# A change to a kernel

A Trainium2 kernel in Tile. Each change is traced through the code before it is run; then its result is given, and at the end why.

## The inputs

From the reference program:

~~~python
D_MODEL = 1024
BATCH = 1
SEQ = 256
DEPTH = 1
CONV_DIM = D_MODEL
CONV_KERNEL = 31
SSM_EXPAND = 2
SSM_DIM = SSM_EXPAND * D_MODEL
SSM_HEAD_DIM = 64
SSM_HEADS = SSM_DIM // SSM_HEAD_DIM
SSM_GROUPS = 4
SSM_STATE = 128
SSM_CONV = 4
SSM_CHUNK = 128
SSM_BC = 2 * SSM_GROUPS * SSM_STATE
FFN_DIM = 2816
FFN_CONV = 3
DN_ALPHA = (2 * DEPTH) ** 0.25
DN_BETA = (8 * DEPTH) ** -0.25
LN_EPS = 1e-5
RMS_EPS = 1e-5
IN_SIZES = (2 * CONV_DIM, SSM_DIM, SSM_DIM + SSM_BC, SSM_HEADS, D_MODEL, D_MODEL)
IN_DIM = sum(IN_SIZES)
MOBA_HEADS = 8
MOBA_HEAD_DIM = 64
MOBA_BLOCK = 256
MOBA_TOPK = 3
MOBA_Q_CHUNK = 64
DIFF_HEADS = 4
DIFF_HEAD_DIM = 64
ATTN_Q_BLOCK = 128
ROPE_THETA = 10000.0
N_GROUPS = 4
EXPERTS_PER_GROUP = 8
N_EXPERTS = N_GROUPS * EXPERTS_PER_GROUP
EXPERT_TOPK = 2
D_EXPERT = 512
NORM_EPS = 1e-6
NEG_INF = -1e30
MOBA_WIDTH = MOBA_HEADS * MOBA_HEAD_DIM
DIFF_QK_WIDTH = DIFF_HEADS * 2 * DIFF_HEAD_DIM
DIFF_V_WIDTH = DIFF_HEADS * 2 * DIFF_HEAD_DIM
def setup_inputs(seed=0):
    out = dict(first_inputs(seed))
    for name, value in second_inputs(seed + 1).items():
        if name != "x":
            out[name + "_2"] = value
    return out
def setup_inputs(seed=0):
    import zlib
    import numpy as np
    out = dict(_drawn_inputs(seed))
    spreads = {}
    factors = {'conv_dw_b': 6.866,
     'conv_ln_g': 5.606,
     'conv_ln_b': 8.0,
     'ssm_conv_b': 8.0,
     'ssm_d': 8.0,
     'ssm_norm_w': 3.841,
     'ffn_dw_b': 6.535,
     'b_ada_2': 2.769,
     'norm1_g_2': 8.0,
     'lambda_q1_2': 6.506,
     'lambda_k1_2': 5.391,
     'lambda_k2_2': 5.193,
     'diff_subln_g_2': 8.0,
     'norm2_g_2': 4.307,
     'b_group_2': 6.414,
     'b_expert_2': 8.0,
     'final_g_2': 2.947}
    for name, (base, spread) in spreads.items():
        noise = np.random.default_rng([zlib.crc32(name.encode()), seed]).standard_normal(out[name].shape)
        drawn = base * np.exp(spread * noise) if base else spread * noise
        out[name] = jnp.asarray(drawn.astype(out[name].dtype))
    for name, factor in factors.items():
        out[name] = (out[name] * factor).astype(out[name].dtype)
    return out
~~~

## The kernel

This version passes the check below. Parts that the changes do not touch are left out, as marked.

~~~python
import math
from contextlib import ExitStack
import numpy as np
import concourse.bass as bass
import concourse.tile as tile
from concourse import mybir
from concourse._compat import with_exitstack
from concourse.masks import make_identity
F32 = mybir.dt.float32
F32R = mybir.dt.float32r
BF16 = mybir.dt.bfloat16
U32 = mybir.dt.uint32
I32 = mybir.dt.int32
AF = mybir.ActivationFunctionType
ALU = mybir.AluOpType
AX = mybir.AxisListType
PSUM = bass.MemoryType.PSUM
P = 128
T = 256
D = 1024
KD = 8
NH = 32
NE = 32
CAP = 64
UNIT = 2048
HALF = 1024
HL = 4
RING, RINGX, RINGA, RINGC, RINGB = 5, 8, 2, 2, 2
FFN = 2816
CK = 31
LN_EPS = 1e-5
RMS_EPS = 1e-5
NORM_EPS = 1e-6
ALPHA = 2.0 ** 0.25
# ... lines 35 to 41 stand in the diff
    def chan(name, src, col, n, kt=8):
        step = min(n, UNIT // kt)
        for j in range(n // step):
            u.append((f"{name}{j}", src, 0, kt, col + step * j, step))
    def tok(name, src, col, kt):
        for k in range(0, kt, 4):
            u.append((f"{name}_{k // 4}", src, k, min(4, kt - k), col, 512))
    for j in range(4):
        chan(f"glu{j}a", "w_in", 256 * j, 256)
        chan(f"glu{j}g", "w_in", 1024 + 256 * j, 256)
    xb = 4096
    for g in range(4):
        u.append((f"bc{g}", "w_in", 0, 8, (xb + 2048 + 128 * g, xb + 2560 + 128 * g), 256))
        chan(f"xs{g}", "w_in", xb + 512 * g, 512)
        tok(f"z{g}", "w_in", 2048 + 512 * g, 8)
    chan("ga", "w_in", 7200, 1024)
    chan("gb", "w_in", 8224, 1024)
    chan("ws", "w_ssm_out", 0, 1024, 16)
    chan("wc", "w_conv_out", 0, 1024)
    for n in range(2):
        tok(f"wo{n}", "w_o", 512 * n, 8)
    for n in range(12):
# ... lines 64 to 79 left out
OFFSET = {}
# ... lines 81 to 112 left out
def layout(inp):
# ... lines 114 to 121 left out
    ex = np.empty((NE, 3, 2, P, UNIT), np.float32)
    for i, n in enumerate(("w_gate_2", "w_up_2")):
        ex[:, i] = sq[n].reshape(NE, 2, 4, P, 512).transpose(0, 1, 3, 2, 4).reshape(NE, 2, P, UNIT)
    ex[:, 2] = sq["w_down_2"].reshape(NE, 4, P, 2, 512).transpose(0, 3, 2, 1, 4).reshape(NE, 2, P, UNIT)
    out["experts"] = ex.reshape(-1)
    for key, group in (("pp", PP), ("pp2", PP2)):
        cols = []
        for n, width in group:
            v = sq[n]
            if n in ("conv_dw_w", "ssm_conv_w", "ffn_dw_w"):
                v = v.reshape(v.shape[0], -1, P).transpose(2, 1, 0).reshape(P, width)
            else:
                v = v.reshape(width, P).T
            cols.append(v)
        out[key] = np.ascontiguousarray(np.concatenate(cols, axis=1))
    out["rs"] = np.concatenate([sq[n].reshape(-1) for n, _ in RS])[None]
    out["rows"] = np.stack([sq[n].reshape(-1) for n in ROWS])
    out["final_g"] = np.ascontiguousarray(sq["final_g_2"].reshape(8, P).T)
    inv = (1.0 / (np.float32(10000.0) ** (np.arange(0, 64, 2, dtype=np.float32) / np.float32(64)))).astype(np.float32)
    ang = np.arange(T, dtype=np.float32)[:, None] * inv[None, :]
    c, s = np.cos(ang).astype(np.float32), np.sin(ang).astype(np.float32)
    out["rope"] = np.concatenate([c, c, -s, s], axis=1)
    return out
class Act:
# ... lines 146 to 156 stand in the diff
    V, S, G, PE = nc.vector, nc.scalar, nc.gpsimd, nc.tensor
    const = ctx.enter_context(tc.tile_pool(name="const", bufs=1, reuse_waits="tile"))
    ring = ctx.enter_context(tc.tile_pool(name="ring", bufs=RING, reuse_waits="tile"))
    tmp = ctx.enter_context(tc.tile_pool(name="tmp", bufs=2, reuse_waits="tile"))
    mm = ctx.enter_context(tc.tile_pool(name="mm", bufs=4, space=PSUM))
    sm = ctx.enter_context(tc.tile_pool(name="sm", bufs=2, space=PSUM))
    ss = ctx.enter_context(tc.tile_pool(name="ss", bufs=2, space=PSUM))
    ehl = ctx.enter_context(ExitStack())
    hl = ehl.enter_context(tc.tile_pool(name="hl", bufs=HL, reuse_waits="tile"))
    dense = ctx.enter_context(ExitStack())
    dcon = dense.enter_context(tc.tile_pool(name="dcon", bufs=1, reuse_waits="tile"))
    def after(ins):
        return tc.issue_after(ins) if ins is not None else ExitStack()
    def bank(pool, name):
        return pool.tile([P, 512], F32, tag="b", name=name)
    def stream(name):
        if name in ready:
            return ready[name][0], name
        off, kt, n = OFFSET[name]
        w = ring.tile([P, UNIT], F32, tag="w", name=f"w_{name}")
        src = I["stream"][off:off + P * kt * n].rearrange("(p m) -> p m", p=P)
        nc.sync.dma_start(w[:, :kt * n], src)
# ... lines 179 to 182 left out
    res = const.tile([P, 2, D], F32, name="res")
# ... lines 184 to 195 left out
    def row(name, pool):
        r = pool.tile([P, D], F32, tag="row", name=f"r_{name}", bufs=2)
        i = ROWS.index(name)
        nc.sync.dma_start(r, I["rows"][i:i + 1, :].to_broadcast([P, D]))
        return r
    def rsqrt(out, in_, scale, eps):
        n = out.free_size()
        first = V.tensor_scalar(out, in_, scale, eps, op0=ALU.mult, op1=ALU.add).ins
# ... lines 204 to 208 left out
    def mode_of(name):
        return modes.get(name, 3)
    sg_pool = dense.enter_context(tc.tile_pool(name="sg", bufs=2, reuse_waits="tile"))
    ada_pool = sg_pool
    def split(h, l, f):
        a = S.activation(h, f, AF.Copy)
        return a.ins, V.tensor_tensor(l, f, h.bitcast(F32), op=ALU.subtract).ins
    def split_act(a, kt, step=4):
        for k in range(0, kt, step):
            s = slice(k, min(kt, k + step))
# ... lines 219 to 221 left out
    def passes(w, name):
        if name in ready:
            return ready.pop(name)[1]
# ... lines 225 to 234 left out
        for i, (ks, cs) in enumerate(cuts):
# ... lines 236 to 238 left out
            got.append((ks, cs, [("h", h), ("l", h), ("h", l)]))
# ... lines 240 to 247 left out
    def gemm_chan(names, x, pool=mm, between={}):
        c, banks, put, last = 0, [], None, None
        for name in names:
            w, _ = stream(name)
            ps_ = passes(w, name)
            for i in range(w.shape[2] // P):
                if c % 2 == 0:
                    banks.append(bank(pool, f"ps_{name}_{i}").rearrange("p (c t) -> p c t", c=2))
                o = banks[-1][:, c % 2, :]
                if c in between:
                    with after(last):
# ... lines 259 to 261 left out
                for j, (k, part, wp) in enumerate(m):
                    with after(put):
                        last = PE.matmul(o, wp, getattr(x, part)[:, k, :],
                                         start=(j == 0), stop=(j == len(m) - 1)).ins
        return banks
    def gemm_tok(name, x, ktot, pool=mm, early=0):
# ... lines 268 to 274 left out
        for u in range(0, ktot, 4):
            w, nm = stream(f"{name}_{u // 4}")
            us.append((u, w.shape[1], passes(w, nm)))
# ... lines 278 to 286 left out
    def to_chan(src, evac, name, kt=8):
        for k in range(0, kt, 2):
            b = bank(sm, f"tr_{name}_{k}").rearrange("p (c t) -> p c t", c=2)
            for c in range(2):
                for t in range(2):
                    m = PE.transpose(b[:, c, t * P:(t + 1) * P], src(t, k + c), ident).ins
            evac(k, b)
        return m
    def affine_split(a, scale, bias, name):
        def evac(k, ps_):
            f = a.f[:, k:k + 2] if a.f is not None else sg_pool.tile([P, 2, T], F32, tag="sg", name=f"f_{name}{k}")
            for c in range(2):
                if k % 4:
                    a.last = V.tensor_scalar(f[:, c, :], ps_[:, c, :], scale(k + c), bias(k + c), op0=ALU.mult, op1=ALU.add).ins
                else:
                    a.act = S.activation(f[:, c, :], ps_[:, c, :], AF.Identity, scale=scale(k + c), bias=bias(k + c)).ins
# ... lines 303 to 306 left out
    def mean_rstd(x, name, eps=LN_EPS):
# ... lines 308 to 313 left out
        rstd.append(rsqrt(r, mv[:, 1:2], 1.0, eps))
        return mv[:, 0:1], r
    def norm_rows(xn, src, t, name, kind, eps=LN_EPS):
        x = src[:, t, :]
# ... lines 318 to 327 left out
        rstd.append(rsqrt(r, s2, 1.0 / D, NORM_EPS))
# ... lines 329 to 331 left out
    def affine_rows(dst, src, g, b, eng):
        for t in range(2):
            eng.tensor_tensor(dst[:, t, :], src[:, t, :], g, op=ALU.mult)
            eng.tensor_tensor(dst[:, t, :], dst[:, t, :], b, op=ALU.add)
    def chan4(x, t, k, name):
        b = bank(sm, f"tr_{name}_{t}{k}").rearrange("p (c t) -> p c t", c=4)
        for c in range(4):
            last = PE.transpose(b[:, c, :], x[:, t, (k + c) * P:(k + c + 1) * P], ident).ins
        return b, last
    def to_chan_split(x, a, scale, bias, name, banks, after):
        for t in range(2):
            tok = slice(t * P, (t + 1) * P)
            for k in range(0, 8, 4):
                b = banks[k // 4][0] if t == 0 else chan4(x, t, k, name)[0]
                f = a.f[:, k:k + 4, tok]
                for c in range(4):
                    if (k == 0) == (t == 0):
                        V.tensor_scalar(f[:, c, :], b[:, c, :], scale(k + c), bias(k + c), op0=ALU.mult, op1=ALU.add)
                    else:
                        with tc.issue_after(after):
                            S.activation(f[:, c, :], b[:, c, :], AF.Identity, scale=scale(k + c), bias=bias(k + c))
                a.act, a.last = split(a.h[:, k:k + 4, tok], a.l[:, k:k + 4, tok], f)
    def scale_bias(dst, src, scale, bias):
        S.activation(dst, src, AF.Identity, scale=scale, bias=bias)
# ... lines 356 to 360 left out
    def load_ada(n, w):
        for i, v in enumerate(w):
            off = OFFSET[f"ada{n}_{i}"][0]
            nc.sync.dma_start(v, I["stream"][off:off + P * UNIT].rearrange("(p m) -> p m", p=P))
            ready[f"ada{n}_{i}"] = (v.rearrange("p (k n) -> p k n", k=4), None)
    pending = []
    def step(n=1):
        for _ in range(n):
            pending.pop(0)()
# ... lines 370 to 374 left out
    def ada(n, pool=mm):
# ... lines 376 to 381 left out
        def evac():
            got.append(ada_pool.tile([P, 512], F32, tag="ada", name=f"sb_ada{n}", bufs=1))
            S.activation(got[0], ps_, AF.Copy)
        pending.append(evac)
        pending.append(lambda: total(n, got[0]))
    def ada_v(n):
        a = ada_pool.tile([P, 512], F32, tag="adv", name=f"sb_ada{n}", bufs=1)
        for i in range(2):
            w, _ = stream(f"ada{n}_{i}")
            for q in range(4):
                c = silu_c[:, 4 * i + q:4 * i + q + 1]
                if i + q:
                    V.scalar_tensor_tensor(a, w[:, q, :], c, a, op0=ALU.mult, op1=ALU.add)
                else:
                    V.tensor_scalar(a, w[:, q, :], c, None, op0=ALU.mult)
        return lambda: total(n, a)
    def mod_rows(col, pool, name):
        got = []
        for h in range(2):
            b = bank(pool, f"mr_{name}{h}")
            for c in range(4):
                PE.matmul(b[:, c * P:(c + 1) * P], col[:, 4 * h + c:4 * h + c + 1].to_broadcast([P, P]), ident,
# ... lines 404 to 417 stand in the diff
            w = rings[which].tile([P, UNIT], F32, tag="w", name=f"we_{e}_{i}")
            off = (6 * e + i) * P * UNIT
            src = I["experts"][off:off + P * UNIT].rearrange("(p m) -> p m", p=P)
            step_ = UNIT // 4 if e == NE - 1 and i > 2 else UNIT
# ... lines 422 to 428 stand in the diff
        hT = act(b1, 8, "hT")
        vpad = b1.tile([P, 8, T + CK - 1], F32, tag="vpad", name="vpad")
        cacc = b1.tile([P, 8, T], F32, tag="cacc", name="cacc")
        b1.tile([P, 8], F32, name="line1")
        ynT = Act(b1.tile([P, 16, T], F32, tag="ynT", name="ynT"))
        gate = {n: b1.tile([P, 8, T], F32, name=f"gate_{n}") for n in ("ga", "gb")}
        acs = b1.tile([P, T], BF16, name="acs")
        nacs = b1.tile([P, 2, 32], F32, name="nacs")
        dt = b1.tile([P, 2, 32], F32, name="dt")
        a_ = b1.tile([P, 2, 32], F32, name="a_")
        dec = b1.tile([P, 2, 32], F32, name="dec")
        with tc.tile_pool(name="pre", bufs=1, reuse_waits="tile") as pre:
            w_dt = pre.tile([P, 8, 32], F32, name="w_dt")
            x_sb = pre.tile([P, 2, D], F32, name="x_sb")
            nc.sync.dma_start(x_sb[:, 0, :], I["x"][0:P, :])
            nc.sync.dma_start(x_sb[:, 1, :], I["x"][P:T, :])
            nc.sync.dma_start(pp, I["pp"])
            xn0 = pre.tile([P, 2, D], F32, name="xn0")
            hT.f = pre.tile([P, 8, T], F32, name="hTf")
            for t in range(2):
                norm_rows(xn0, x_sb, t, "in", "ln")
# ... lines 450 to 473 left out
                slots = const.tile([P, CAP], F32, name="slots")
# ... lines 475 to 479 left out
            for j in range(4):
                with after(evacs[0] if j == 0 else None), after(evacs[1] if j == 0 else None):
# ... lines 482 to 485 left out
                if j == 1:
                    nc.sync.dma_start(w_dt, I["w_dt"])
                    nc.sync.dma_start(rs, I["rs"].to_broadcast([P, NRS]))
                    nc.sync.dma_start(pp2, I["pp2"])
# ... lines 490 to 536 left out
            rest = pre.tile([P, T], F32, name="rest")
            V.tensor_copy(acs[:96], pcs[:96, :T])
            for i in (1, 2):
                q = [slice(32 * j, 32 * j + 32) for j in range(i, 3)]
                for r in q:
                    V.tensor_tensor(rest[r], pcs[r, :T] if i == 1 else rest[r], acs[r], op=ALU.subtract)
                for r in q:
                    V.tensor_copy(acs[r], rest[r])
# ... lines 545 to 557 left out
        with tc.tile_pool(name="grp", bufs=1, reuse_waits="tile") as grp:
# ... lines 559 to 573 left out
            def ssd_core(g):
                bcT, xsT, zs = ssd.pop(g)
                h8 = slice(8 * g, 8 * g + 8)
# ... lines 577 to 600 left out
                for c in range(2):
                    tok = slice(c * P, (c + 1) * P)
# ... lines 603 to 607 left out
                    for q in range(2):
# ... lines 609 to 618 left out
                        ems.append(em)
# ... lines 620 to 658 left out
        rw = erw.enter_context(tc.tile_pool(name="rw", bufs=1, reuse_waits="tile", side="right"))
        late = e1.enter_context(tc.tile_pool(name="late", bufs=1, reuse_waits="tile"))
# ... lines 661 to 678 left out
        both = [P, 2, T]
# ... lines 680 to 684 left out
        for i in range(0, 8, 2):
            V.scalar_tensor_tensor(cacc[:, i:i + 2, :], b[:, None, :T].to_broadcast(both), -1.0 / D, cacc[:, i:i + 2, :],
# ... lines 687 to 694 left out
        rsqrt(crs, b[:, 0:2], 1.0 / D, LN_EPS)
# ... lines 696 to 698 left out
        rrow = b[:, None, :T].to_broadcast(both)
# ... lines 700 to 707 left out
        for n, i in ((4, "h"), (5, "l")):
            w = late.tile([P, 2, UNIT], F32, tag=f"ynT_{i}", name=f"w_ada{n}")
# ... lines 710 to 728 left out
    with ExitStack() as e2:
        b2 = e2.enter_context(tc.tile_pool(name="b2", bufs=1, reuse_waits="tile"))
        xn1 = b2.tile([P, 2, D], F32, tag="xn1", name="xn1")
# ... lines 732 to 736 left out
        with tc.issue_after(first.ins), tc.issue_after(h1T.last):
# ... lines 738 to 740 left out
        w_ada = [b2.tile([P, UNIT], F32, name=f"w_ada{i}") for i in range(3)]
# ... lines 742 to 745 left out
        for j in range(11):
# ... lines 747 to 750 left out
            if j == 2:
# ... lines 752 to 755 left out
                load_ada(7, (w_ada[2], b2.tile([P, UNIT], F32, tag="xn1", name="w_ada3")))
            cv = []
            for b, ps_ in enumerate(banks):
# ... lines 759 to 765 left out
                cv.append(o)
# ... lines 767 to 769 left out
        load_ada(8, [b2.tile([P, UNIT], F32, tag=i, name=f"w_ada8{i}") for i in ("ah", "al")])
# ... lines 771 to 779 left out
        xr = ring.tile([P, UNIT], F32, tag="w", name="xr").rearrange("p (t c) -> p t c", t=2)
        for t in range(2):
# ... lines 782 to 786 left out
            squared = norm_rows(xr, res, t, "n1", "rms")[1].ins
            if t == 0:
                u0 = [chan4(xr, t, k, "u") for k in (0, 4)]
# ... lines 790 to 793 left out
    with ExitStack() as e3:
        dense.close()
        b3o = e3.enter_context(tc.tile_pool(name="b3o", bufs=1, reuse_waits="tile"))
        for t in ("km", "vm", "qm", "kd"):
            b3o.tile([P, 4, T], F32, tag=t, name=f"{t}_")
        sg_pool = e3.enter_context(tc.tile_pool(name="sg2", bufs=2, reuse_waits="tile"))
        ec = e3.enter_context(ExitStack())
        dcon = ec.enter_context(tc.tile_pool(name="dcon2", bufs=1, reuse_waits="tile"))
# ... lines 802 to 808 left out
        eo = e3.enter_context(ExitStack())
        b3 = eo.enter_context(tc.tile_pool(name="b3", bufs=1, reuse_waits="tile"))
        eu = eo.enter_context(ExitStack())
        erw.close()
        rings["ringx"] = ctx.enter_context(tc.tile_pool(name="ringx", bufs=RINGX, reuse_waits="tile", side="right"))
        b3u = eu.enter_context(tc.tile_pool(name="b3u", bufs=1, reuse_waits="tile", side="right"))
        uT = act(b3u, 8, "uT", f=b3.tile([P, 8, T], F32, tag="gate_gm", name="uTf"))
        b3u.tile([P, 16], F32, name="line3")
        nc.sync.dma_start(rope, I["rope"].rearrange("(t p) c -> p t c", p=P))
        ob = RSO["b_group_2"]
        nc.sync.dma_start(rs, I["rs"][:, ob:ob + 36].to_broadcast([P, 36]))
        nc.sync.dma_start(w_rt, I["w_route"])
        to_chan_split(xr, uT, lambda k: s1[:, k:k + 1], lambda k: mod[:, k:k + 1], "u", u0, squared)
# ... lines 822 to 828 left out
        att = eu.enter_context(tc.tile_pool(name="att", bufs=1, reuse_waits="tile"))
        erot = eu.enter_context(ExitStack())
        rot = erot.enter_context(tc.tile_pool(name="rot", bufs=1, reuse_waits="tile"))
# ... lines 832 to 854 left out
        def softmax_parts(qT, kT, i, name):
# ... lines 856 to 858 left out
            for h in range(2):
                with after(m):
                    m = PE.matmul(banks[h][:, :3 * P], ident_b, mask_b.rearrange("p a b -> p (a b)"), start=True, stop=False).ins
            for q, k, b in ((slice(0, P), slice(0, P), slice(0, P)), (slice(P, T), slice(0, T), slice(P, 3 * P))):
                for h in range(2):
                    r = slice(64 * h, 64 * h + 64)
                    with after(m):
                        m = PE.matmul(banks[h][:, b], qT[r, i, q], kT[r, i, k], start=False, stop=(b.start > 0)).ins
            for h in range(2):
# ... lines 868 to 876 left out
                got.append((pr, sm_))
# ... lines 878 to 885 left out
        halves = (slice(0, P), slice(P, 384))
        def gates(n):
            for j in range(4):
                (ps_,) = gemm_chan([f"{n}{j}"], uT)
                S.activation(gate2[n][:, 2 * j:2 * j + 2, :], ps_, AF.Tanh, scale=0.5)
                if n == "gm" or j < 2:
                    prefetch(1)
# ... lines 893 to 908 left out
        prefetch(2)
        erot.close()
        sof = eu.enter_context(tc.tile_pool(name="sof", bufs=1, reuse_waits="tile"))
        omT = act(b3o, 4, "omT", tags=("km", "vm"), f=qmT)
        for i in range(4):
            parts = softmax_parts(qmT, kmT, i, "m")
            pts = []
            for h, (pr, r) in enumerate(parts):
                for q in range(2):
                    V.tensor_scalar(pr[:, halves[q]], pr[:, halves[q]], r[:, q:q + 1], None, op0=ALU.mult)
                pts.append(transposed(pr, f"m{i}{h}"))
            po = bank(ss, f"om{i}")
            m = None
            for t in range(2):
                for h in (1, 0):
                    c = slice(128 * i + 64 * h, 128 * i + 64 * h + 64)
                    with after(m):
                        m = PE.matmul(po[64 * h:64 * h + 64, t * P:T], vm[:, t, c], pts[h][:, t * T:T + t * P], start=(t == 0), stop=(t == 1)).ins
# ... lines 927 to 933 left out
        for i in range(4):
# ... lines 935 to 942 left out
            c = slice(128 * i, 128 * i + 128)
# ... lines 944 to 959 left out
        eu.close()
# ... lines 961 to 963 left out
        moe = ctx.enter_context(tc.tile_pool(name="moe", bufs=1, reuse_waits="tile", side="right"))
        rings["ringa"] = ctx.enter_context(tc.tile_pool(name="ringa", bufs=RINGA, reuse_waits="tile", side="right"))
        def osb(name):
            return moe.tile([P, 2, 512], F32, tag="osb", name=name)
        def small(name, shape, dt=F32):
            return moe.tile([P, *shape], dt, name=name)
# ... lines 970 to 976 left out
        g1 = osb("g1")
        g2 = moe.tile([P, 2, 512], F32, name="g2")
        for h, b in enumerate(mod_rows(mod[:, 16:24], sm, "g1")):
            S.activation(g1[:, h], b, AF.Copy)
        s2 = moe.tile([P, 8], F32, name="s2")
        V.tensor_scalar(s2, mod[:, 32:40], 1.0, None, op0=ALU.add)
        V.tensor_tensor(s2, s2, par("norm2_g_2", 0, 8), op=ALU.mult)
        rq = moe.tile([P, 2, 4], F32, name="rq")
        wr = moe.tile([P, 8, 36], F32, name="wr")
        V.tensor_tensor(wr, w_rt, s2[:, :, None].to_broadcast([P, 8, 36]), op=ALU.mult)
        shs = moe.tile([P, 36], F32, name="shs")
# ... lines 988 to 992 left out
        lgb = moe.tile([P, 36], F32, name="lgb")
        V.tensor_tensor(lgb, shw[:, :36], rs, op=ALU.add)
        prefetch(RINGA)
        mgT = Act(None, *(Halves(*(b3o.tile([P, 4, T], F32R, tag=t, name=f"mgT_{t}") for t in tags))
                          for tags in (("km", "qm"), ("vm", "kd"))))
        for j, ps_ in enumerate(gemm_chan(units("pd", 2), odT)):
# ... lines 999 to 1001 left out
            h, l = (x.parts[j // 2][:, 2 * (j % 2):2 * (j % 2) + 2] for x in (mgT.h, mgT.l))
            S.activation(h, gm, AF.Copy, scale=0.5)
            V.scalar_tensor_tensor(l, gm, 0.5, h.bitcast(F32), op0=ALU.mult, op1=ALU.subtract)
        eo.close()
        ec.close()
        rings["ringc"] = ctx.enter_context(tc.tile_pool(name="ringc", bufs=RINGC, reuse_waits="tile", side="right"))
        rt = e3.enter_context(tc.tile_pool(name="rt", bufs=1, reuse_waits="tile"))
        flat = g2.rearrange("p a b -> p (a b)")
        used = [0]
        def temp(name, shape, dt=F32):
# ... lines 1012 to 1017 left out
            return x if len(shape) == 1 else x.rearrange("p (%s) -> p %s" % (("a b", "a b") if len(shape) == 2 else ("a b c", "a b c")), **dict(zip("abc", shape)))
        squares = moe.tile([P, 1024], F32, tag="obl", name="squares")
# ... lines 1020 to 1025 left out
        def rows(t, c0, n, part, ps_, order_=None):
            c = slice(c0, c0 + n)
# ... lines 1028 to 1030 left out
            with after(order_):
                S.activation(squares[:, c], res[:, t, c], AF.Square, scale=D ** -0.5, accum_out=rq[:, t, part:part + 1])
        def turned(t, k0, n, eng):
            b = bank((sm, ss)[t], f"tr_x2_{t}{k0}")
            for k in range(n):
                m = PE.transpose(b[:, k * P:(k + 1) * P], res[:, t, (k0 + k) * P:(k0 + k + 1) * P], ident).ins
# ... lines 1037 to 1039 left out
            else:
                copies.append(S.activation(x, b[:, :n * P], AF.Copy).ins)
            return m
        def logits(t, k0, n):
            for k in range(k0, k0 + n):
                m = PE.matmul(plg[t][:, :36], xT[t][:, k * P:(k + 1) * P], wr[:, k, :], start=(k == 0), stop=(k == 7)).ins
# ... lines 1046 to 1053 left out
        def factor(t, parts):
            r = r2[:, t:t + 1]
            if parts > 2:
# ... lines 1057 to 1059 left out
        def choose(t):
# ... lines 1061 to 1071 left out
            found.append((gm, em, ep, oh1))
            return V.scalar_tensor_tensor(selb[:, t], slots[:, :32], ep[:, 0:1], oh1, op0=ALU.is_equal, op1=ALU.add).ins
        def number(t):
            m = PE.matmul(ppos[:, 32 * t:32 * t + 32], before_b, selb[:, t], start=True, stop=(t == 0)).ins
            if t:
                m = PE.matmul(ppos[:, 32:64], ones_b, selb[:, 0], start=False, stop=True).ins
# ... lines 1078 to 1087 left out
        def wu1(b, part):
# ... lines 1089 to 1093 left out
            return i.ins
        def after_all(m, *steps):
            for f, *a in steps:
                with after(m):
                    m = f(*a)
            return m
        m = after_all(None, (wu1, 0, 0), (turned, 0, 0, 4, S), (wu1, 1, 0), (wu1, 2, 0), (turned, 1, 0, 4, S),
                      (wu1, 0, 1), (logits, 0, 0, 4), (wu1, 1, 1), (wu1, 2, 1), (logits, 1, 0, 4),
                      (wu1, 0, 2), (wu1, 0, 3))
        rows(0, 512, 512, 1, pw[0][0])
        factor(0, 2)
        m = after_all(m, (wu1, 1, 2), (wu1, 1, 3), (wu1, 2, 2), (turned, 0, 4, 4, S))
        rows(1, 512, 256, 1, pw[1][0][:, :256], copies[-1])
        m = after_all(m, (wu1, 2, 3))
        rows(1, 768, 256, 2, pw[2][0][:, :256])
        m = after_all(m, (logits, 0, 4, 4), (turned, 1, 4, 2, S), (turned, 1, 6, 2, S), (logits, 1, 4, 2))
        chosen = choose(0)
        ppos = bank(sm, "ppos")
        factor(1, 3)
        m = after_all(m, (logits, 1, 6, 2))
        with after(chosen):
            choose(1)
        prefetch(RINGC + 1)
    ehl.close()
# ... lines 1118 to 1123 stand in the diff
        for h in range(2):
            for i, x in enumerate(parts):
                for t in range(2):
                    for k in range(4):
                        m = PE.matmul(xb[h][:, k * P:(k + 1) * P], x(t, 4 * h + k), oh[:, t].rearrange("p e c -> p (e c)"),
                                      start=(i == t == k == 0), stop=(i == len(parts) - 1 and t == 1 and k == 3)).ins
        return xb, m
    def place(dst, p, t, w=None):
        for e in range(2):
            q = slice(2 * p + e, 2 * p + e + 1)
            if w:
                i = V.tensor_scalar(dst[:, t, e], far, pos[:, t, q], w(q), op0=ALU.is_equal, op1=ALU.mult)
            else:
                i = V.tensor_scalar(dst[:, t, e], far, pos[:, t, q], None, op0=ALU.is_equal)
        return i.ins
    spreads = []
    def spread(p, xb):
        xg = moe2.tile([P, 8, P], F32, tag="xg", name=f"xg{p}")
        for k in range(8):
            src = xb[k // 4][:, (k % 4) * P:(k % 4 + 1) * P]
            if k < 4:
                scale_bias(xg[:, k, :], src, s2[:, k:k + 1], mod[:, 24 + k:25 + k])
            else:
                spreads.append(V.tensor_scalar(xg[:, k, :], src, s2[:, k:k + 1], mod[:, 24 + k:25 + k], op0=ALU.mult, op1=ALU.add).ins)
# ... lines 1148 to 1151 left out
    def residual(t, h):
        return PE.matmul(acc[t][h], ident, res[:, t, h * 512:(h + 1) * 512], start=True, stop=False).ins
    def first_gather(t, h):
        for k in range(4):
            m = PE.matmul(xb0[h][:, k * P:(k + 1) * P], res[:, t, (4 * h + k) * P:(4 * h + k + 1) * P],
                          oh0[:, t].rearrange("p e c -> p (e c)"), start=(t == k == 0), stop=(t == 1 and k == 3)).ins
# ... lines 1158 to 1162 left out
    first = after_all(m, (residual, 1, 1), (first_gather, 0, 1), (first_gather, 1, 0), (first_gather, 1, 1))
    def weights():
        for t, (gm, em, ep, oh1) in enumerate(found):
            ng, gs, w, gx = temp(f"ng{t}", [2]), temp(f"gs{t}", [1]), temp(f"w{t}", [2]), temp(f"gx{t}", [4])
            oh0_ = temp(f"oh0{t}", [32])
            V.tensor_scalar(oh0_, slots[:, :32], ep[:, 0:1], None, op0=ALU.is_equal)
            V.tensor_scalar(ng[:, 0:1], gm[:, 0:1], -1.0, None, op0=ALU.mult)
            V.tensor_scalar(ng[:, 1:2], em[:, 0:1], -1.0, None, op0=ALU.mult)
            S.activation(gx, lgg[:, t, 0:4], AF.Exp, bias=ng[:, 0:1], accum_out=gs)
            S.activation(w[:, 1:2], em[:, 1:2], AF.Exp, bias=ng[:, 1:2])
            V.tensor_scalar(w[:, 0:1], w[:, 1:2], 1.0, gs, op0=ALU.add, op1=ALU.mult)
            V.reciprocal(w[:, 0:1], w[:, 0:1])
            V.tensor_tensor(w[:, 1:2], w[:, 1:2], w[:, 0:1], op=ALU.mult)
            V.tensor_scalar(wte[:, t], oh0_, w[:, 0:1], None, op0=ALU.mult)
            V.scalar_tensor_tensor(wte[:, t], oh1, w[:, 1:2], wte[:, t], op0=ALU.mult, op1=ALU.add)
        PE.matmul(ppos[:, 64:96], ones_b, selb[:, 0], start=True, stop=False)
        PE.matmul(ppos[:, 64:96], ones_b, selb[:, 1], start=False, stop=True)
        cmax = temp("cmax", [1])
        V.tensor_reduce(cmax, ppos[:, 64:96], axis=AX.X, op=ALU.max)
        V.tensor_copy(cmax_i, cmax)
        V.scalar_tensor_tensor(wover, pos, CAP - 1024.0, wte, op0=ALU.is_ge, op1=ALU.mult)
# ... lines 1184 to 1194 stand in the diff
    def every_expert():
# ... lines 1196 to 1202 stand in the diff
            for c in range(2):
                for t in range(2):
                    PE.transpose(b[:, c, t * P:(t + 1) * P], xr[:, t, (k + c) * P:(k + c + 1) * P], ident)
                scale_bias(hT2[:, k + c, :], b[:, c, :], s2[:, k + c:k + c + 1], mod[:, 24 + k + c:25 + k + c])
        over = ring.tile([P, UNIT], F32, tag="w", name="over")
        hd, ob, dg = over[:, :512], over[:, 1024:1536], over[:, 1536:1536 + P]
        hdT = over[:, 512:1024].rearrange("p (f c) -> p f c", f=4)
        ecount = moe.tile([P, 1], F32, name="ecount")
        V.memset(ecount, 0.0)
        with tc.For_i(0, NE, 1) as e:
            msk = over[:, 1664:1664 + 2 * NE].rearrange("p (t e) -> p t e", t=2)
            wcol = moe.tile([P, 2], F32, name="wcol")
            V.tensor_scalar(msk, slots[:, None, :NE].to_broadcast([P, 2, NE]), ecount, None, op0=ALU.is_equal)
            V.tensor_tensor(msk, msk, wover, op=ALU.mult)
            V.tensor_reduce(wcol, msk, axis=AX.X, op=ALU.add)
            V.tensor_scalar(ecount, ecount, 1.0, None, op0=ALU.add)
            def unit(i, t):
                u = ring.tile([P, UNIT], F32, tag="w", name=f"wo_{i}{t}")
                nc.sync.dma_start(u, I["experts"][bass.ds(e * (6 * P * UNIT) + i * (P * UNIT), P * UNIT)].rearrange("(p m) -> p m", p=P))
                return u.rearrange("p (k n) -> p k n", k=4)
            for t in range(2):
                pgu = [bank(sm, f"og{t}{i}") for i in range(2)]
                for i in range(4):
                    u = unit(i, t)
                    for k in range(4):
                        PE.matmul(pgu[i // 2], hT2[:, 4 * (i % 2) + k, t * P:(t + 1) * P], u[:, k, :],
                                  start=(i % 2 == 0 and k == 0), stop=(i % 2 == 1 and k == 3))
                S.activation(hd, pgu[0], AF.Silu)
                V.tensor_tensor(hd, hd, pgu[1], op=ALU.mult)
                b = bank(ss, f"oht{t}")
                for f in range(4):
                    PE.transpose(b[:, f * P:(f + 1) * P], hd[:, f * P:(f + 1) * P], ident)
                S.activation(hdT, b.rearrange("p (f c) -> p f c", f=4), AF.Copy)
                V.tensor_scalar(dg, ident, wcol[:, t:t + 1], None, op0=ALU.mult)
                for h in range(2):
                    u = unit(4 + h, t)
                    pd = bank(sm, f"opd{t}{h}")
                    for f in range(4):
                        PE.matmul(pd, hdT[:, f, :], u[:, f, :], start=(f == 0), stop=(f == 3))
                    V.tensor_tensor(ob, pd, g2[:, h, :], op=ALU.mult)
                    PE.matmul(acc[t][h], dg, ob, start=False, stop=False)
    def g2_rows():
# ... lines 1245 to 1256 stand in the diff
            for t in range(2):
                b = (half[t][:, :D], half[t][:, D:], part3[:, t])[i]
                S.activation(b, rest[t], AF.Copy)
                if i < 2:
                    V.tensor_tensor(rest[t], rest[t], b, op=ALU.subtract)
    waiting = None
    done = None
    def add_up(cm, obs, hs=(0, 1), stop=False):
        for h in hs:
            for i, o in enumerate(obs):
# ... lines 1267 to 1277 stand in the diff
            for i in loads:
                read.enter_context(after(i.ins))
        ow = moe2.tile([P, 2, 2, CAP], F32, tag="ow", name=f"ow{p}")
        for t in range(2):
            place(ow, p, t, lambda q: wte[:, t, q])
        owf = ow.rearrange("p t e c -> p t (e c)")
        pgu = [bank(sm, f"pg{p}"), bank(sm, f"pu{p}")]
        def gate_up(j):
            for i in (2 * j, 2 * j + 1):
                for k in range(4):
                    for e in range(2):
                        m = PE.matmul(pgu[j][64 * e:64 * e + 64, :], xg[:, 4 * (i % 2) + k, 64 * e:64 * e + 64], w[i][e][:, k, :],
                                      start=(i % 2 == 0 and k == 0), stop=(i % 2 == 1 and k == 3))
            return m.ins
        def places():
# ... lines 1293 to 1307 stand in the diff
            with after(m):
# ... lines 1309 to 1316 stand in the diff
        with after(m):
            if waiting and not last:
                m = add_up(*waiting)
        with after(m):
            b = bank(ss, f"ht{p}")
            hdT = hdt(f"hdT{p}")
            for f in range(4):
                m = PE.transpose(b[:, f * P:(f + 1) * P], hd[:, f * P:(f + 1) * P], ident).ins
                if last and f % 2:
                    c = slice(f - 1, f + 1)
                    S.activation(hdT[:, c], b.rearrange("p (f c) -> p f c", f=4)[:, c], AF.Copy)
            if not last:
                S.activation(hdT, b.rearrange("p (f c) -> p f c", f=4), AF.Copy)
        if not last:
            oh = moe2.tile([P, 2, 2, CAP], BF16, tag="oh", name=f"oh{p + 1}")
            for t in range(2):
                with after(placed if p == 0 else None):
                    place(oh, p + 1, t)
            with after(m):
                xb, m = gather(p + 1, oh, parts)
                xg = spread(p + 1, xb)
        if not last:
            with after(m):
                wpl, cm, m = places()
# ... lines 1341 to 1350 stand in the diff
        obs = [moe.tile([P, 2, 512], F32R, tag=t, name=f"{t}{p}") for t in ("osb", "obl")]
        halves2 = [slice(0, T), slice(T, 2 * T)]
        if last:
            o1 = ring.tile([P, 512], F32, tag="w", name="o1")
        def down(h):
            pd = bank(sm, f"pd{p}{h}")
            for f in range(4):
                for e in range(2):
                    m = PE.matmul(pd[64 * e:64 * e + 64, :], hdT[:, f, 64 * e:64 * e + 64], w[4 + h][e][:, f, :],
                                  start=(f == 0), stop=(f == 3))
            o = o1 if last and h else hid(f"ob{p}{h}")
            for c in halves2 if last and h else (slice(0, 512),):
                V.scalar_tensor_tensor(o[:, c], pd[:, c], wpl, g2[:, h, c], op0=ALU.mult, op1=ALU.mult)
            if not (last and h):
                split(obs[0][:, h, :], obs[1][:, h, :], o)
            return m.ins
        with after(m):
            done = down(0)
        with after(done):
            done = down(1)
        if last:
            with after(done):
                done = add_up(cm, obs, (0,), True)
            with after(done):
                for t in range(2):
                    for j in range(2):
                        c = slice(j * T, (j + 1) * T)
                        PE.matmul(acc[t][1][:, c], cm.bitcast(F32)[:, t * P:(t + 1) * P], o1[:, c], start=False, stop=(j == 1))
        else:
# ... lines 1380 to 1386 stand in the diff
    for t in range(2):
        S.activation(y[:, t, :512], acc[t][0], AF.Square, scale=D ** -0.5, accum_out=q[:, t, 0:1])
        V.tensor_scalar(q[:, t, 0:1], q[:, t, 0:1], NORM_EPS, None, op0=ALU.add)
        V.tensor_tensor(yg[:, t, 0], acc[t][0], fgr[:, 0], op=ALU.mult)
    rr = [moe.tile([P, 1], F32, name=f"fr{t}") for t in range(2)]
    sums = []
    for t, r in enumerate(rr):
        squared = S.activation(y[:, t, 512:], acc[t][1], AF.Square, scale=D ** -0.5, accum_out=q[:, t, 1:2]).ins
        sums.append(V.tensor_tensor(r, q[:, t, 0:1], q[:, t, 1:2], op=ALU.add).ins)
        G.tensor_tensor(r, r, neghalf[:, 0:1], op=ALU.pow)
    for t, r in enumerate(rr):
        with after(squared), after(sums[-1]):
            S.activation(y[:, t, :512], yg[:, t, 0], AF.Copy, scale=r)
            nc.sync.dma_start(out[t * P:(t + 1) * P, :512], y[:, t, :512])
            V.scalar_tensor_tensor(y[:, t, 512:], acc[t][1], r, fgr[:, 1], op0=ALU.mult, op1=ALU.mult)
            nc.sync.dma_start(out[t * P:(t + 1) * P, 512:], y[:, t, 512:])
WSJ = 1
MODES = {n: 4 for n in ("ws0", "ws1", "ws2", "ws3", "wo1_1", "dn1_5", "qm_1", "glu0a0")}
def kernel(**inputs):
    import concourse.bacc as bacc
    from concourse.bass_utils import run_bass_kernel_spmd as run
    arrays = {f"in_{k}": v for k, v in layout(inputs).items()}
    nc = bacc.Bacc("TRN2", target_bir_lowering=False, num_devices=1, dynamic_dma_scratch_size=256)
    I = {k[3:]: nc.dram_tensor(k, v.shape, mybir.dt.from_np(v.dtype), kind="ExternalInput").ap() for k, v in arrays.items()}
    o = nc.dram_tensor("out_0", (T, D), F32, kind="ExternalOutput").ap()
    with tile.TileContext(nc) as tc:
        block_kernel(tc, I, o, MODES)
    r = run(nc, [arrays], core_ids=[0])
    return r.results[0]["out_0"].reshape(1, T, D)
~~~

## The check

Each version is built for the chip and then run in the instruction-level simulator with its race detector on. The run must end, and the outputs must be finite and agree with the reference within bounds. A version can fail by a data race, a semaphore race, a deadlock, NaN or inf, wrong values, a read of memory that it has not written, or a refusal by the build. The simulator fills memory that was never written with NaN and refuses most reads of bytes that still belong to an earlier tile. Tile gives a tile its slot at its first write; tiles of one tag take their slots in the order in which the code first writes them, while other ready work may be reordered; a deadlock over slots is found when the kernel is built. The race detector takes semaphore waits and drains, with what follows from them, as order. Queue order serves between TensorE's matmuls and transposes, except in the row-tile case below; on another engine it does not order a compute instruction's write after an earlier compute instruction's read, whatever the distance. It also counts as data races, when nothing orders them, two engines on one PSUM bank and 32-partition quadrant, reads included; two matmuls from different row tiles of one tiling mode into one bank and quadrant; and two Pool instructions in which different Q7 cores both read or both write the same 16 partitions, the cores being counted from each operand's start partition. A wait on an engine's compute instruction covers its earlier compute instructions. Most reads of SBUF or PSUM bytes last written under another tensor's name are refused, padding included.

## Change 1, to the kernel above

~~~diff
--- before.py
+++ after.py
@@ -35,7 +35,7 @@
 LAM_INIT = 0.8 - 0.6 * math.exp(-0.3 * 0)
 NEG = -1e30
 WARM = 25
-GENERAL = 10
+GENERAL = 14
 PMC = 6
 def _units():
     u = []
@@ -146,11 +146,11 @@
     def __init__(self, f=None, h=None, l=None):
         self.f, self.h, self.l = f, h, l
 class Halves:
-    def __init__(self, *parts):
-        self.parts = parts
+    def __init__(self, *parts, n=4):
+        self.parts, self.n = parts, n
     def __getitem__(self, i):
         p, k, *r = i
-        return self.parts[k // 4][(p, k % 4, *r)]
+        return self.parts[k // self.n][(p, k % self.n, *r)]
 @with_exitstack
 def block_kernel(ctx, tc, I, out, modes):
     nc = tc.nc
@@ -404,14 +404,16 @@
                           start=True, stop=True)
             got.append(b)
         return got
-    fetched, rings = [], {"ring": ring}
+    fetched, rings = {}, {"ring": ring}
+    LAID = (4, 5)
+    queue = [c for c in range(6 * NE) if c not in LAID]
     slots_ = (["ringx"] * RINGX + ["ringa"] * RINGA + ["ring"] + ["ringc"] * RINGC + ["ring"] * (RING - 1) + ["ringb"] * RINGB
               + ["ringe"] + ["ringd"] * RINGB + ["ringe"])
     asked = [None]
     def prefetch(n):
-        while n > 0 and len(fetched) < 6 * NE:
+        while n > 0 and queue:
             n -= 1
-            c = len(fetched)
+            c = queue.pop(0)
             e, i = 2 * (c // 12) + c % 2, (c % 12) // 2
             which = slots_.pop(next(j for j, r in enumerate(slots_) if c < 6 * NE - 12 or r != "ring"))
             slots_.append(which)
@@ -422,7 +424,7 @@
             for j in range(0, UNIT, step_):
                 with after(asked[0]):
                     asked[0] = nc.sync.dma_start(w[:, j:j + step_], src[:, j:j + step_]).ins
-            fetched.append(w.rearrange("p (k n) -> p k n", k=4))
+            fetched[c] = w.rearrange("p (k n) -> p k n", k=4)
     erw = ctx.enter_context(ExitStack())
     with ExitStack() as e1:
         b1 = e1.enter_context(tc.tile_pool(name="b1", bufs=1, reuse_waits="tile"))
@@ -1118,6 +1120,18 @@
     rings.update((n, ctx.enter_context(tc.tile_pool(name=n, bufs=RINGB, reuse_waits="tile"))) for n in ("ringb", "ringd", "ringe"))
     prefetch(RING - 1 + 3 * RINGB)
     moe2 = ctx.enter_context(tc.tile_pool(name="moe2", bufs=1, reuse_waits="tile"))
+    eov = ctx.enter_context(ExitStack())
+    ov = eov.enter_context(tc.tile_pool(name="ov", bufs=1, reuse_waits="tile"))
+    def laid():
+        u = [ov.tile([P, 4, 512], F32, name="ov0"), Halves(*(moe.tile([P, 2, 512], F32, tag=t, name=f"ov_{t}") for t in ("osb", "obl")), n=2)]
+        for c, x in zip(LAID, u):
+            off = (6 * (c % 2) + c // 2) * P * UNIT
+            src = I["experts"][off:off + P * UNIT].rearrange("(p k n) -> p k n", p=P, k=4)
+            for t, k in ((x, slice(0, 4)),) if c == LAID[0] else zip(x.parts, (slice(0, 2), slice(2, 4))):
+                with after(asked[0]):
+                    asked[0] = nc.sync.dma_start(t, src[:, k]).ins
+            fetched[c] = x
+    laid()
     def gather(p, oh, parts):
         xb = [bank(ss, f"xg{p}{h}") for h in range(2)]
         m = None
@@ -1184,11 +1198,11 @@
     xg = spread(0, xb0)
     with after(spreads[-1]):
         weights()
-    mo3 = ctx.enter_context(tc.tile_pool(name="mo3", bufs=1, reuse_waits="tile"))
+    later = {}
     def hid(name):
-        return mo3.tile([P, 512], F32, tag="hid", name=name)
+        return later["mo3"].tile([P, 512], F32, tag="hid", name=name)
     def hdt(name):
-        return mo3.tile([P, 4, P], F32, tag="hdT", name=name)
+        return later["mo3"].tile([P, 4, P], F32, tag="hdT", name=name)
     def past_capacity():
         with tc.If(full > CAP):
             every_expert()
@@ -1196,7 +1210,7 @@
         xr = ring.tile([P, 2, D], F32, tag="w", name="xr2")
         for t in range(2):
             V.tensor_tensor(xr[:, t], half[t][:, :D], half[t][:, D:], op=ALU.add)
-            V.tensor_tensor(xr[:, t], xr[:, t], part3[:, t], op=ALU.add)
+            V.tensor_tensor(xr[:, t], xr[:, t], later["part3"][:, t], op=ALU.add)
         hT2 = ring.tile([P, 8, T], F32, tag="w", name="hT2")
         for k in range(0, 8, 2):
             b = bank(ss, f"tr_h2_{k}").rearrange("p (c t) -> p c t", c=2)
@@ -1245,12 +1259,12 @@
         for h, b in enumerate(mod_rows(mod[:, 40:48], sm, "g2")):
             S.activation(g2[:, h], b, AF.Copy)
     half = [res[:, t, :].bitcast(BF16) for t in range(2)]
-    part3 = mo3.tile([P, 2, D], BF16, tag="part3", name="part3")
     parts = [lambda t, k: half[t][:, k * P:(k + 1) * P], lambda t, k: half[t][:, D + k * P:D + (k + 1) * P],
-             lambda t, k: part3[:, t, k * P:(k + 1) * P]]
+             lambda t, k: later["part3"][:, t, k * P:(k + 1) * P]]
     def split_rows():
-        rest = [osb("rest0").rearrange("p a b -> p (a b)"),
-                moe.tile([P, 2, 512], F32, tag="obl", name="rest1").rearrange("p a b -> p (a b)")]
+        both = rings["ringx"].tile([P, 2, D], F32, tag="w", name="rest")
+        rest = [both[:, t] for t in range(2)]
+        part3 = later["part3"]
         for t in range(2):
             V.tensor_scalar(rest[t], res[:, t], r2[:, t:t + 1], None, op0=ALU.mult)
         for i in range(3):
@@ -1267,11 +1281,9 @@
                 for t in range(2):
                     m = PE.matmul(acc[t][h], cm[:, t * P:(t + 1) * P], o[:, h, :], start=False, stop=stop and i == 1)
         return m.ins
-    with after(spreads[3]):
-        split_rows()
     for p in range(NE // 2):
         last = p == NE // 2 - 1
-        w = [fetched[12 * p + 2 * i:12 * p + 2 * i + 2] for i in range(6)]
+        w = [[fetched[12 * p + 2 * i + e] for e in range(2)] for i in range(6)]
         if p == GENERAL:
             loads, (full,) = nc.values_load_multi_w_load_instructions(cmax_i[0:1, 0:1], min_val=0, max_val=T)
             read = ctx.enter_context(ExitStack())
@@ -1293,15 +1305,23 @@
             b = bank(ss, f"cm{p}")
             for t in range(2):
                 m = PE.transpose(b[:, t * P:(t + 1) * P], owf[:, t, :], ident).ins
-            wpl = mo3.tile([P, 1], F32, tag="wpl", name=f"wpl{p}")
+            wpl = later["mo3"].tile([P, 1], F32, tag="wpl", name=f"wpl{p}")
             V.tensor_reduce(wpl, b[:, :T], axis=AX.X, op=ALU.add)
-            cm = mo3.tile([P, T], F32R, tag="cm", name=f"cm{p}")
+            cm = later["mo3"].tile([P, T], F32R, tag="cm", name=f"cm{p}")
             V.tensor_scalar(cm, b[:, :T], 0.0, None, op0=ALU.not_equal)
             return wpl, cm, m
         with after(done or first):
             m = gate_up(0)
         if p == GENERAL:
             read.close()
+        if p == 0:
+            with after(m):
+                m = gate_up(1)
+            eov.close()
+            later["mo3"] = ctx.enter_context(tc.tile_pool(name="mo3", bufs=1, reuse_waits="tile"))
+            later["part3"] = later["mo3"].tile([P, 2, D], BF16, tag="part3", name="part3")
+            with after(spreads[3]):
+                split_rows()
         hd = hid(f"hid{p}")
         S.activation(hd, pgu[0], AF.Silu)
         if last:
@@ -1309,8 +1329,9 @@
                 m = add_up(*waiting)
             with after(m):
                 wpl, cm, m = places()
-        with after(m):
-            m = gate_up(1)
+        if p:
+            with after(m):
+                m = gate_up(1)
         for j in range(2):
             c = slice(j * T, (j + 1) * T)
             V.tensor_tensor(hd[:, c], hd[:, c], pgu[1][:, c], op=ALU.mult)
@@ -1341,10 +1362,10 @@
         if p == 0:
             with after(m):
                 g2_rows()
-            fgc = mo3.tile([P, 8], F32, name="fgc")
+            fgc = later["mo3"].tile([P, 8], F32, name="fgc")
             nc.sync.dma_start(fgc, I["final_g"])
         if p == NE // 2 - 2:
-            fgr = mo3.tile([P, 2, 512], F32, tag="part3", name="fgr")
+            fgr = later["mo3"].tile([P, 2, 512], F32, tag="part3", name="fgr")
             with after(m):
                 for h, b in enumerate(mod_rows(fgc, sm, "fg")):
                     S.activation(fgr[:, h], b, AF.Copy)
@@ -1380,7 +1401,7 @@
             waiting = (cm, obs)
         if p == GENERAL:
             past_capacity()
-        prefetch(12)
+        prefetch(12 if p else 12 - len(LAID))
     y = ring.tile([P, 2, D], F32, tag="w", name="y")
     yg = ring.tile([P, 2, 2, 512], F32, tag="w", name="yg")
     q = moe.tile([P, 2, 2], F32, name="fq")
~~~

### Trace

1. Hunks in order.
 - `GENERAL` 10 to 14: moves the register load of `full` and the call of `past_capacity`.
 - `Halves` gains `n`.
 - `fetched` becomes a dict, `queue` leaves out chunks 4 and 5, and `prefetch` pops from it.
 - `laid()` puts chunk 4 in `ov0` (new pool `ov`) and chunk 5 in two `moe` tiles of tags `osb` and `obl`.
 - `mo3` opens later, and `part3`, `hid` and `hdt` go through `later`.
 - `split_rows` takes its scratch from `ringx` and is called inside p == 0.
 - `w` indexes the dict.
 - At p == 0, `gate_up(1)` moves before `split_rows`.
 - `fgc` and `fgr` come from `later["mo3"]`; `fgr` keeps tag `part3`.
 - The trip p == 0 prefetches 10 chunks.

2. `Halves` with n=2. For chunk 5, `w[2][1][:, k, :]` gives `parts[k // 2][(:, k % 2, :)]`. k = 0, 1 use the `osb` tile and k = 2, 3 the `obl` tile. The DMA fills them from `slice(0, 2)` and `slice(2, 4)`. `mgT` keeps the default n=4. Consistent.

3. Address of the laid chunks. `prefetch` uses e = 2*(c//12) + c%2 and i = (c%12)//2, so c=4 is (0, 2) and c=5 is (1, 2), at units 2 and 8. `6 * (c % 2) + c // 2` gives 2 and 8. Equal.

4. Are keys present when read? Before the loop, `prefetch` is called for 8 ringx, 2 ringa, RINGC+1 = 3 and 4+6 = 10 chunks, which is 23. With 4 and 5 skipped, the highest key is 24. p=0 needs 0..11 and p=1 needs 12..23. After p=0 ten more reach 34, and after p=1 the top is 46, while p=2 needs up to 35. After p=13 the top is 34 + 156 = 190, and p=14 adds 191 for p=15. No KeyError.

5. Ring slots around `rest`. Pair 0 holds ringx with chunks 0–3 and 6–9. `rest` is the ninth ringx tile. Chunks 0..3 are read by `gate_up(0)`, which is issued before it, so a slot comes free. The next eight ringx tiles need the slots of the remaining pair-0 chunks and that of `rest`, which `split_rows` releases. No cycle here.

6. `mo3` opens after `eov.close()`, possibly over `ov0`. The first write there waits for the release of `ov0`, whose readers are the `gate_up(1)` matmuls at i=2. These were placed before, and depend on `xg`, the DMAs and `pgu`, none of which needs `mo3`. `hid` and `places` at p=0 are called after `later["mo3"]` is set. The lambda for `part3` is first used in `gather(1, ...)`, after `split_rows`, which writes `part3`. This closes.

7. Tags `osb` and `obl`: `g1` and `squares` precede, then the laid halves, then `obs` of pair 0. `obs` is written by `split` in `down`, after `gate_up(1)`. The earlier `rest0` and `rest1` are gone from these tags. No cycle is visible; lines 1158–1162 are left out.

8. Why might 14 be chosen? `every_expert` takes `xr2`, `hT2`, `over` and the `wo_` tiles from `ring`, so no fetched chunk that is still needed may hold ring slots. With 23 places in `slots_`, chunk c >= 6 sits at place (c-2) % 23 up to c = 179. At the end of p=14 the outstanding chunks are 180..190, and the condition `c < 6 * NE - 12 or r != "ring"` keeps them out of ring. Chunks 173 and 176..179 sit in ring and belong to pair 14, which is done by then in code order. At p=10 the outstanding chunks 132 and 133 would be at places 15 and 16, both `ring`. So 14 serves the ring. The question is what else 14 meets.

9. At p = NE // 2 - 2 = 32 // 2 - 2 = 14 the code also has `fgr = later["mo3"].tile([P, 2, 512], F32, tag="part3", name="fgr")`. `mo3` has `bufs=1`, so `fgr` can get its slot only once `part3` is released. Who reads `part3`?
 - `gather(p + 1, oh, parts)` at p=14, the last gather, stands before the `fgr` block. That one is harmless.
 - `every_expert` has `V.tensor_tensor(xr[:, t], xr[:, t], later["part3"][:, t], op=ALU.add)`. It is called by `if p == GENERAL: past_capacity()`, which at p=14 stands after the `fgr` block and after `down(0)` and `down(1)`.
 With GENERAL = 10 that read preceded `fgr` by four trips. Now it follows the first write of `fgr`. The dict still names the `part3` tile, so it is the old tile that is read.

10. Can the scheduler simply place the If before the writes of `fgr`? A release depends on all accessors, so `S.activation(fgr[:, h], b, AF.Copy)` must wait for the read in the If. The banks `b` come from `mod_rows(fgc, sm, "fg")`, two tiles of `sm`, tag `b`, and `sm` has `bufs=2`. The order of first writes in `sm` tag `b` is: `mr_fg0`, `mr_fg1`, `pd14 0`, `pd14 1`, then inside the If `og00`, `og01`, `opd...`.
 - `mr_fg0` and `mr_fg1` are freed only by the activations into `fgr`.
 - `pd140` needs one of those two slots.
 - `og00` comes after `pd140` and `pd141`.
 - The If is scheduled as one discrete unit, so its read of `part3` cannot finish apart from its `og` tiles.
 The loop is closed: `fgr` waits for `part3`, which waits for the If, which waits for `sm` slots, which wait for `fgr`. The runtime value of `full` does not matter, since the If is built either way.

11. Is there a way out through tile size or another slot? `part3` is [P, 2, D] BF16, 4096 bytes, and `fgr` 4096 bytes, one tag, one slot. No alternative exists.

12. Remaining places. `prefetch(12 if p else 10)` matches the ten ring-held chunks of pair 0. `o1`, `y` and `yg` follow pair 14's ring chunks. Space: `ov` (8 KiB) opens above `moe2`, where `mo3` opened before the change, and closes before the later `mo3` opens; by the printed lines `mo3` takes more than 9 KiB, so `ov` needs no more than `mo3` did.

13. Weighing: the slot cycle of steps 9 and 10 is present on every schedule and is met while the kernel is built. Were the builder to let `fgr` take the slot early instead, the later read of `part3` would be a read of bytes no longer its own, which is second in rank. The forecast is a deadlock over slots at build.

Verdict before the run: it deadlocks (chance of passing: 4 in 100).

### Result

The version deadlocked.

~~~text
DeadlockException: Deadlock detected!
Tile fgr_10893 (needed by I-10904, InstActivation from kernel.py::1371) is waiting for a slot of tag 'part3' of pool 'mo3' (bufs=1); all of that tag's slots are held by part3_8233.
Tile pd140_10908 (needed by I-10909, InstMatmult from kernel.py::1380) is waiting for a slot of tag 'b' of pool 'sm' (bufs=2); all of that tag's slots are held by mr_fg0_10894, mr_fg1_10899.
If the tiles on a line above must be live at the same time, raise bufs= for their tag or give some of them another tag.
  line 1433, in kernel: with tile.TileContext(nc) as tc:
~~~

## Trying a fix

Steps 9 and 10 found it: `fgr_10893` waits for `part3_8233`, which the If at p == 14 still has to read, while `pd140_10908` waits for `mr_fg0_10894` and `mr_fg1_10899`. A repair must write `fgr` after that If; step 8 rules out 10.

~~~diff
--- before.py
+++ after.py
@@ -1365,9 +1365,4 @@
             fgc = later["mo3"].tile([P, 8], F32, name="fgc")
             nc.sync.dma_start(fgc, I["final_g"])
-        if p == NE // 2 - 2:
-            fgr = later["mo3"].tile([P, 2, 512], F32, tag="part3", name="fgr")
-            with after(m):
-                for h, b in enumerate(mod_rows(fgc, sm, "fg")):
-                    S.activation(fgr[:, h], b, AF.Copy)
         obs = [moe.tile([P, 2, 512], F32R, tag=t, name=f"{t}{p}") for t in ("osb", "obl")]
         halves2 = [slice(0, T), slice(T, 2 * T)]
@@ -1402,4 +1397,9 @@
         if p == GENERAL:
             past_capacity()
+        if p == NE // 2 - 2:
+            fgr = later["mo3"].tile([P, 2, 512], F32, tag="part3", name="fgr")
+            with after(done):
+                for h, b in enumerate(mod_rows(fgc, sm, "fg")):
+                    S.activation(fgr[:, h], b, AF.Copy)
         prefetch(12 if p else 12 - len(LAID))
     y = ring.tile([P, 2, D], F32, tag="w", name="y")
~~~

With the block after the If, `part3` has no later reader, and `pd140`, `pd141` and the If's banks come before `mr_fg0` and `mr_fg1`, so neither wait closes a loop. `fgr` is still written before its readers after the loop, and no space is added. The risk is a second fault, hidden so far: a race or a stale read around `ov`, `mo3` or the laid halves, which the deadlock kept from being run. Chance of passing: 80 in 100.

The patched version passed the check.

The run confirms that writing `fgr` after the If ends both waits; the patched version was not run on a chip. The patch cures the fault and keeps the change whole. `with after(done)` in place of `with after(m)` was not tested alone. "must write `fgr` after that If" is false: a tag of its own would also end the wait on `part3`, given the space.

## Why change 1 failed

Two waits close the loop. In the first, a tag with one buffer gives its slot on only when every accessor of the tile in it is done. It comes from the release that depends on all accessors and from the message's line on the held slot. In the second, the If that still reads `part3` takes its `sm` banks after `pd140`, whose slot only the writes of `fgr` can free. Without the second wait, the writes of `fgr` could be placed after the If. Before the change, `GENERAL = 10` protected these lines: the read of `part3` in `every_expert` stood ahead of the first write of `fgr` in the code.

On a chip. The build stops while the instructions are being ordered, so no program exists and nothing reaches a chip.

The trace in hindsight. Steps 9 and 10 decided it, and they hold. Step 8's rule that no chunk still needed may hold a `ring` slot is assumed, and so is the fix's claim that it rules out 10: the pool has five slots, two held chunks would leave three, and no run shown tests the rule. Step 4's eight ringx fetches assume that `gates` is called once for each of two names, in lines left out. Step 7 admits left-out lines. The patched version settles that `ov`, `mo3`, the `rest` slot and the moved `gate_up(1)` build and pass the check together. Step 13's alternative, an early slot for `fgr` and a late read of `part3`, did not occur, and the patched version has that read before `fgr`.

To carry over. When a call is moved later in the code, list the tiles it reads and look for a tile that needs one of their slots and is first written before the call. The build deadlocks if the call in turn needs something that this write must free, here PSUM slots.
